# A change to a kernel

A Trainium2 kernel in Tile. Each change is traced through the code before it is run; then its result is given, and at the end why.

## The inputs

From the reference program:

~~~python
D_MODEL = 1024
BATCH = 1
SEQ = 512
DEPTH = 1
HEAD_DIM = 64
MOBA_HEADS = 8
SB_HEADS = 8
MOBA_WIDTH = MOBA_HEADS * HEAD_DIM
SB_WIDTH = SB_HEADS * HEAD_DIM
MOBA_BLOCK = 256
MOBA_TOPK = 3
MOBA_QCHUNK = 64
SB_QBLOCK = 128
ROPE_THETA = 10000.0
D_FF = 2816
CONV_WIDTH = 3
N_BRANCHES = 2
RMS_EPS = 1e-6
NEG = -1e30
IN_SIZES = (MOBA_WIDTH, MOBA_WIDTH, MOBA_WIDTH, SB_WIDTH, SB_WIDTH, SB_WIDTH, N_BRANCHES * D_MODEL)
IN_COLS = sum(IN_SIZES)
IN_SPLITS = tuple(int(s) for s in np.cumsum(IN_SIZES)[:-1])
kernel_name = "hybrid_moba_stickbreaking_convglu"
_drawn_inputs = setup_inputs
def setup_inputs(seed: int = 0) -> dict:
    key = jax.random.key(seed)
    ks = jax.random.split(key, 14)
    f32 = jnp.float32
    nrm = lambda k, shape, fan: jax.random.normal(k, shape, f32) * (fan ** -0.5)
    return {
        "x": jax.random.normal(ks[0], (BATCH, SEQ, D_MODEL), f32),
        "g_mix": 1.0 + 0.01 * jax.random.normal(ks[1], (DEPTH, D_MODEL), f32),
        "w_in": nrm(ks[2], (DEPTH, D_MODEL, IN_COLS), D_MODEL),
        "b_gate": 0.01 * jax.random.normal(ks[3], (DEPTH, N_BRANCHES * D_MODEL), f32),
        "w_branch_a": nrm(ks[4], (DEPTH, MOBA_WIDTH, D_MODEL), MOBA_WIDTH),
        "w_branch_b": nrm(ks[5], (DEPTH, SB_WIDTH, D_MODEL), SB_WIDTH),
        "w_out": nrm(ks[6], (DEPTH, D_MODEL, D_MODEL), D_MODEL),
        "g_ffn": 1.0 + 0.01 * jax.random.normal(ks[7], (DEPTH, D_MODEL), f32),
        "w_up": nrm(ks[8], (DEPTH, D_MODEL, 2 * D_FF), D_MODEL),
        "conv_w": nrm(ks[9], (DEPTH, CONV_WIDTH, 2 * D_FF), CONV_WIDTH),
        "conv_b": 0.01 * jax.random.normal(ks[10], (DEPTH, 2 * D_FF), f32),
        "w_down": nrm(ks[11], (DEPTH, D_FF, D_MODEL), D_FF),
        "g_final": 1.0 + 0.01 * jax.random.normal(ks[12], (D_MODEL,), f32),
    }
def setup_inputs(seed=0):
    import zlib
    import numpy as np
    out = dict(_drawn_inputs(seed))
    spreads = {}
    factors = {'g_mix': 8.0, 'b_gate': 30.934, 'g_ffn': 32.687, 'conv_b': 32.635, 'g_final': 33.324}
    for name, (base, spread) in spreads.items():
        noise = np.random.default_rng([zlib.crc32(name.encode()), seed]).standard_normal(out[name].shape)
        drawn = base * np.exp(spread * noise) if base else spread * noise
        out[name] = __import__('jax').numpy.asarray(drawn.astype(out[name].dtype))
    for name, factor in factors.items():
        out[name] = (out[name] * factor).astype(out[name].dtype)
    return out
~~~

## The kernel

This version passes the check below.

~~~python
from contextlib import ExitStack
import numpy as np
import concourse.bass as bass
import concourse.tile as tile
from concourse import mybir
from concourse._compat import with_exitstack
from concourse.masks import make_identity
F32 = mybir.dt.float32
F32R = mybir.dt.float32r
BF = mybir.dt.bfloat16
AF = mybir.ActivationFunctionType
OP = mybir.AluOpType
AX = mybir.AxisListType
PSUM = bass.MemoryType.PSUM
S = 512
D = 1024
KT = D // 128
QT = S // 128
FF = 2816
FT = FF // 128
EPS = 1e-6
NG = 3
NWARM = 8
LAST = 4
WORDER = ([(n, k) for n in ("qk0", "va") for k in range(4)] + [("vb", g, h) for g in range(2) for h in range(2)]
          + [("mqk", p, n) for p in (2, 3) for n in range(2)] + [("sqk", p, n) for p in range(4) for n in range(2)]
          + [("g", i, b) for i in range(KT) for b in range(2)] + [("ab", i) for i in range(KT)]
          + [("out", i) for i in range(KT)] + [("up", i, b) for i in range(FT) for b in range(2)]
          + [("down", k) for k in range(FT)])
WIDX = {k: i for i, k in enumerate(WORDER)}
NEG = -1e30
@with_exitstack
def trunk_layer(ctx: ExitStack, tc: tile.TileContext, xT: bass.AP, w: bass.AP, vec: bass.AP,
                gfin: bass.AP, trig: bass.AP, out: bass.AP):
    nc = tc.nc
    def pool(stack, name, bufs, space=None, side=None):
        kw = {}
        if space is not None:
            kw["space"] = space
        if side is not None:
            kw["side"] = side
        return stack.enter_context(tc.tile_pool(name=name, bufs=bufs, reuse_waits="tile", **kw))
    consts = pool(ctx, "consts", 1)
    wraw = pool(ctx, "wraw", 3)
    wsp = pool(ctx, "wsp", 3)
    def wload(key, pieces=1, dst=None, eng=None):
        raw = wraw.tile([128, 1024], F32, name="raw")
        hi = (dst or wsp).tile([128, 1024], F32R, name="whi")
        lo = (dst or wsp).tile([128, 1024], F32R, name="wlo")
        n = 1024 // pieces
        for i in range(pieces):
            sl = slice(i * n, (i + 1) * n)
            (eng if eng is not None and i < 2 else nc.sync).dma_start(raw[:, sl], w[WIDX[key]][:, sl])
            if eng is not None and i == 1:
                nc.scalar.preload_act_table_set("sqrt_and_others")
        for i in range(pieces):
            sl = slice(i * n, (i + 1) * n)
            nc.scalar.activation(hi[:, sl], raw[:, sl], AF.Copy)
            nc.vector.tensor_sub(lo[:, sl], raw[:, sl], hi[:, sl].bitcast(F32))
        return hi, lo
    def mm3(ps, a, b, start, stop):
        nc.tensor.matmul(ps, a[0], b[0], start=start, stop=False)
        nc.tensor.matmul(ps, a[0], b[1], start=False, stop=False)
        nc.tensor.matmul(ps, a[1], b[0], start=False, stop=stop)
    def blk(t, k, n=128):
        return t[0][:, k * n:(k + 1) * n], t[1][:, k * n:(k + 1) * n]
    nvec = vec.shape[1]
    vecs = consts.tile([128, nvec], F32, name="vecs")
    gffn = vecs[:, 0:8]
    bgate = vecs[:, 8:24]
    cw = vecs[:, 24:24 + 3 * 44].rearrange("p (i t) -> p i t", i=3)
    cb = vecs[:, 156:200]
    warmb = consts.tile([128, 512], BF, name="warmb")
    nc.vector.memset(warmb, 0.0)
    ident = consts.tile([128, 128], F32, name="ident")
    make_identity(nc, ident)
    identb = consts.tile([128, 128], BF, name="identb")
    nc.vector.tensor_copy(identb, ident)
    ones = consts.tile([128, 2], F32, name="ones")
    nc.vector.memset(ones, 1.0)
    mf = consts.tile([128, 128], F32, name="mf")
    nc.gpsimd.memset(mf, 0.0)
    nc.gpsimd.affine_select(out=mf, in_=mf, pattern=[[-1, 128]], compare_op=OP.is_ge, fill=NEG, base=0,
                            channel_multiplier=1)
    maskb = consts.tile([128, 128], BF, name="maskb")
    nc.vector.tensor_copy(maskb, mf)
    pad = pool(ctx, "pad", 1, side="right")
    padt = pad.tile([128, 72], F32, name="padt")
    nc.vector.memset(padt, 0.0)
    ysta = ExitStack()
    yp = pool(ysta, "yp", 1, side="right")
    yhl = {("a", p): yp.tile([128, 2, S], F32R, name=f"ya{p}") for p in range(4)}
    hp = pool(ysta, "hp", 1, side="right")
    xg = [hp.tile([128, 2, S], F32R, name=f"xg{k}") for k in range(KT)]
    rb = hp.tile([128, S], F32, name="rb")
    asta = ExitStack()
    vp = pool(asta, "vp", 1)
    vb = vp.tile([128, QT, 512], F32, name="vb")
    def rstd_cols(sq, psp, tag, name):
        ps = psp.tile([128, 512], F32, name=tag)
        for t in range(QT):
            nc.tensor.matmul(ps[:, 2 * t:2 * t + 2], sq[:, t * 128:(t + 1) * 128], ones, start=True, stop=True)
        v = consts.tile([128, QT], F32, name=name + "v")
        nc.vector.tensor_scalar(v, ps[:, 0:2 * QT:2], 1.0 / D, EPS, op0=OP.mult, op1=OP.add)
        return rsqrt(v, QT, name)
    def rsqrt(v, n, name):
        s = consts.tile([128, n], F32, name=name + "s")
        nc.scalar.activation(s, v, AF.Sqrt)
        r = consts.tile([128, n], F32, name=name + "r")
        nc.vector.reciprocal(r, s)
        t = consts.tile([128, n], F32, name=name + "t")
        nc.vector.tensor_mul(t, r, r)
        nc.vector.scalar_tensor_tensor(t, t, -0.5, v, op0=OP.mult, op1=OP.mult)
        nc.vector.scalar_tensor_tensor(r, t, 1.5, r, op0=OP.add, op1=OP.mult)
        return r
    def bcast_rows(r, psp, tag, dst):
        ps = psp.tile([128, 512], F32, name=tag)
        for t in range(QT):
            nc.tensor.transpose(ps[:, t * 128:(t + 1) * 128], r[:, t:t + 1].to_broadcast([128, 128]), ident)
        nc.vector.tensor_copy(dst, ps)
    psA = ExitStack()
    pmm = pool(psA, "pmm", 2, PSUM)
    hlp = pool(asta, "hlp", 2)
    st1 = ExitStack()
    xp = pool(st1, "xp", 6)
    swp0 = pool(st1, "swp0", 4)
    p1 = pool(st1, "p1", 1, PSUM)
    ssq = xp.tile([128, S], F32, name="ssq", bufs=1)
    qk0 = [p1.tile([128, S], F32, name=f"q{j}") for j in range(4)]
    warm = pmm.tile([128, 512], F32, name="mm")
    for _ in range(NWARM):
        nc.tensor.matmul(warm, warmb[:, :128], warmb, start=True, stop=True)
    xks = {}
    def square(k):
        sq = xp.tile([128, S], F32, name="sq", bufs=2)
        nc.scalar.activation(sq, xks[k][:, :S], AF.Square)
        if k == 0:
            nc.vector.tensor_copy(ssq, sq)
        else:
            nc.vector.tensor_add(ssq, ssq, sq)
    for k in range(KT):
        xk = xks[k] = xp.tile([128, S + 1], F32, name="xk")
        nc.sync.dma_start(xk, xT[k])
        if k % 2 == 0:
            w0 = wload(("qk0", k // 2), 4 if k == 0 else 2, eng=nc.scalar if k == 0 else None)
        if k == 1:
            nc.sync.dma_start(vecs, vec)
        gm = xk[:, S:]
        if k == 0:
            nc.vector.tensor_scalar(xg[k][:, 0], xk[:, :S], gm, None, op0=OP.mult)
        else:
            xgi = nc.scalar.activation(xg[k][:, 0], xk[:, :S], AF.Copy, scale=gm)
        nc.vector.scalar_tensor_tensor(xg[k][:, 1], xk[:, :S], gm, xg[k][:, 0].bitcast(F32),
                                       op0=OP.mult, op1=OP.subtract)
        if k >= 3:
            with tc.issue_after(xgi.ins):
                square(k - 3)
        if k == KT - 1:
            for j in range(k - 2, KT):
                square(j)
            r1 = rstd_cols(ssq, pmm, "mm", "n1")
        for n, (i, j) in enumerate(((0, 0), (0, 1), (1, 0))):
            for c in range(4):
                nc.tensor.matmul(qk0[c], w0[i][:, (k % 2) * 512 + c * 128:(k % 2) * 512 + (c + 1) * 128],
                                 xg[k][:, j], start=(k == 0 and n == 0), stop=(k == KT - 1 and n == 2))
    bcast_rows(r1, pmm, "mm", rb)
    def vproj_a():
        ps = [pool_.tile([128, S], F32, name=n) for pool_, n in ((pmm, "mm"), (pmm, "mm"), (p1, "v0"), (p1, "v1"))]
        for k in range(KT):
            if k % 2 == 0:
                wt = wload(("va", k // 2))
            for t in range(QT):
                a = (xg[k][:, 0, t * 128:(t + 1) * 128], xg[k][:, 1, t * 128:(t + 1) * 128])
                mm3(ps[t], a, blk(wt, k % 2, 512), k == 0, k == KT - 1)
        for t in range(QT):
            if t % 2:
                nc.scalar.activation(va[:, t], ps[t], AF.Copy, scale=r1[:, t:t + 1])
            else:
                nc.vector.tensor_scalar(va[:, t], ps[t], r1[:, t:t + 1], None, op0=OP.mult)
    def vproj_b(g):
        wt = tuple(wload(("vb", g, h)) for h in range(2))
        for t in range(QT):
            if t % 2 == 0:
                ps = pmm.tile([128, S], F32, name="mm")
            o = ps[:, (t % 2) * 256:(t % 2 + 1) * 256]
            for k in range(KT):
                a = (xg[k][:, 0, t * 128:(t + 1) * 128], xg[k][:, 1, t * 128:(t + 1) * 128])
                mm3(o, a, blk(wt[k // 4], k % 4, 256), k == 0, k == KT - 1)
            if t % 2:
                dst = vb[:, t - 1:t + 1, g * 256:(g + 1) * 256]
                nc.scalar.activation(dst[:, 0], ps[:, :256], AF.Copy, scale=r1[:, t - 1:t])
                nc.vector.tensor_scalar(dst[:, 1], o, r1[:, t:t + 1], None, op0=OP.mult)
    mst = ExitStack()
    mp = pool(mst, "mp", 1, side="right")
    va = mp.tile([128, QT, 512], F32, name="va")
    rt = pool(mst, "rt", 2, side="right")
    mqkp = pool(mst, "mqkp", 4, side="right")
    swp = pool(mst, "swp", 2, side="right")
    tg = mp.tile([128, 2, S], F32, name="tg")
    nc.sync.dma_start(tg, trig)
    for i in range(2):
        nc.vector.tensor_mul(tg[:, i], tg[:, i], rb)
    def proj(wt):
        ps = pmm.tile([128, S], F32, name="mm")
        for k in range(KT):
            mm3(ps, blk(wt, k), (xg[k][:, 0], xg[k][:, 1]), k == 0, k == KT - 1)
        return ps
    def split_out(hl, o):
        nc.scalar.activation(hl[:, 0], o, AF.Copy)
        nc.vector.tensor_sub(hl[:, 1], o, hl[:, 0].bitcast(F32))
    stk = {}
    mq = {}
    def moba_half(p, n, P, tmp):
        pc = tmp.tile([128, S], F32, name="pc")
        nc.scalar.activation(pc, P, AF.Copy, scale=(0.125, 1.0)[n])
        sw = tmp.tile([128, S], F32, name="sw")
        for r in range(0, 128, 32):
            nc.scalar.dma_start(sw[r:r + 32], pc[r ^ 32:(r ^ 32) + 32])
        m1 = rt.tile([128, S], F32, name="m1")
        nc.vector.tensor_mul(m1, pc, tg[:, 0])
        nc.vector.tensor_mul(sw, sw, tg[:, 1])
        nc.vector.tensor_add(m1, m1, sw)
        hl = mqkp.tile([128, 2, S], F32R, name=f"hl{n}")
        split_out(hl, m1)
        mq.setdefault(p, []).append(hl)
        if n:
            stk["a", p] = [(*mq[p], h * 64) for h in range(2)]
    def moba_qk(p):
        for n in range(2):
            moba_half(p, n, proj(wload(("mqk", p, n))), swp)
    def sb_qk(p):
        sc = {}
        for n, nm in enumerate(("q", "k")):
            ps = proj(wload(("sqk", p, n)))
            o = hlp.tile([128, S], F32, name="o")
            if nm == "q":
                nc.vector.scalar_tensor_tensor(o, ps, 0.125, rb, op0=OP.mult, op1=OP.mult)
            else:
                nc.vector.tensor_mul(o, ps, rb)
            sc[nm] = sqkp.tile([128, 2, S], F32R, name=f"hl{nm}")
            split_out(sc[nm], o)
        stk["b", p] = [(sc["q"], sc["k"], h * 64) for h in range(2)]
    UNITS = ((0, 1), (2,), (3,))
    def scores(br, p, seg):
        sc = psc.tile([128, 2, 512], F32, name="sc")
        if br == "a":
            for j, (qt, o, n) in enumerate(seg):
                for h in range(2):
                    nc.tensor.matmul(sc[:, h, o + n - 128:o + n], identb, maskb, start=j == 0, stop=False,
                                     skip_group_check=True)
        for qt, o, n in seg:
            for m, (c, d) in enumerate(((0, 0), (0, 1), (1, 0))):
                for h in range(2):
                    q, k, r0 = stk[br, p][h]
                    nc.tensor.matmul(sc[:, h, o:o + n], q[r0:r0 + 64, c, qt * 128:(qt + 1) * 128],
                                     k[r0:r0 + 64, d, :n], start=br == "b" and m == 0, stop=m == 2,
                                     skip_group_check=True)
        return sc
    def weights_a(sc, seg):
        st_ = att.tile([128, 2, 4], F32, name="st", bufs=4)
        a = att.tile([128, 2, 512], F32, name="a1")
        for j, (qt, o, n) in enumerate(seg):
            nc.vector.reduce_max(st_[:, 0, 2 * j:2 * j + 2], sc[:, :, o:o + n], axis=AX.X, negate=True)
        for j, (qt, o, n) in enumerate(seg):
            for h in range(2):
                i = 2 * j + h
                nc.scalar.activation(a[:, h, o:o + n], sc[:, h, o:o + n], AF.Exp, bias=st_[:, 0, i:i + 1],
                                     accum_out=st_[:, 1, i:i + 1])
        nc.vector.reciprocal(st_[:, 1, :2 * len(seg)], st_[:, 1, :2 * len(seg)])
        for j, (qt, o, n) in enumerate(seg):
            for h in range(2):
                i = 2 * j + h
                nc.vector.tensor_scalar(a[:, h, o:o + n], a[:, h, o:o + n], st_[:, 1, i:i + 1], None, op0=OP.mult)
        return a
    def weights_b(sc, seg):
        W = seg[-1][1] + seg[-1][2]
        s1 = att.tile([128, 2, 512], F32, name="a1")
        nc.scalar.activation(s1[:, :, :W], sc[:, :, :W], AF.Sigmoid, scale=-1.0)
        be = att.tile([128, 2, 512], F32, name="a2")
        nc.scalar.activation(be[:, :, :W], sc[:, :, :W], AF.Sigmoid)
        for z, fill in ((s1, 1.0), (be, 0.0)):
            for qt, o, n in seg:
                zz = z[:, :, o + n - 128:o + n]
                nc.gpsimd.affine_select(out=zz, in_=zz, pattern=[[0, 2], [-1, 128]], compare_op=OP.is_ge,
                                        fill=fill, base=-1, channel_multiplier=1)
        R = att.tile([128, 2, 514], F32, name="R", bufs=2)
        for j, (qt, o, n) in enumerate(seg):
            r0 = o + j
            nc.vector.memset(R[:, :, r0 + n:r0 + n + 1], 1.0)
            for h in range(2):
                z = s1[:, h, o:o + n]
                nc.vector.tensor_tensor_scan(R[:, h, r0:r0 + n][:, ::-1], z[:, ::-1], z, 1.0,
                                             op0=OP.mult, op1=OP.bypass)
            nc.vector.tensor_mul(be[:, :, o:o + n], be[:, :, o:o + n], R[:, :, r0 + 1:r0 + n + 1])
        return be
    def attend(br, pairs):
        v = va if br == "a" else vb
        aT = {p: atp.tile([128, 2, 10 * 128], F32, name="aT") for p in pairs}
        for u, qts in enumerate(UNITS):
            seg = []
            for qt in qts:
                seg.append((qt, sum(s[2] for s in seg), (qt + 1) * 128))
            W = seg[-1][1] + seg[-1][2]
            scs = [scores(br, p, seg) for p in pairs]
            ws = [(weights_a if br == "a" else weights_b)(sc, seg) for sc in scs]
            for p, a in zip(pairs, ws):
                tp = ptr.tile([128, 2, 512], F32, name="tp")
                for h in range(2):
                    for c in range(0, W, 128):
                        last = nc.tensor.transpose(tp[:, h, c:c + 128], a[:, h, c:c + 128], ident)
                o = seg[0][0] * (seg[0][0] + 1) // 2 * 128
                if br == "b" or u % 2:
                    nc.scalar.activation(aT[p][:, :, o:o + W], tp[:, :, :W], AF.Copy)
                else:
                    nc.vector.tensor_copy(aT[p][:, :, o:o + W], tp[:, :, :W])
        av = ptr.tile([128, 2, 512], F32, name="tp")
        with tc.issue_after(last.ins):
            for j, p in enumerate(pairs):
                for qt in range(QT):
                    o = qt * (qt + 1) // 2 * 128
                    for kb in range(qt + 1):
                        for h in range(2):
                            nc.tensor.matmul(av[h * 64:(h + 1) * 64, j, qt * 128:(qt + 1) * 128],
                                             v[:, kb, (2 * p + h) * 64:(2 * p + h + 1) * 64],
                                             aT[p][:, h, o + kb * 128:o + (kb + 1) * 128],
                                             start=(kb == 0), stop=(kb == qt))
        for j, p in enumerate(pairs):
            y = yhl[br, p]
            nc.scalar.activation(y[:, 0], av[:, j], AF.Copy)
            nc.vector.tensor_sub(y[:, 1], av[:, j], y[:, 0].bitcast(F32))
    for p in range(2):
        for n in range(2):
            moba_half(p, n, qk0[2 * n + p], swp0)
    vproj_a()
    st1.close()
    atp = pool(asta, "atp", 2)
    att = pool(asta, "att", 2)
    psc = pool(psA, "psc", 2, PSUM)
    ptr = pool(psA, "ptr", 1, PSUM)
    attend("a", (0, 1))
    moba_qk(2)
    moba_qk(3)
    attend("a", (2, 3))
    mst.close()
    ybp = pool(ysta, "ybp", 1, side="right")
    for p in range(4):
        yhl["b", p] = ybp.tile([128, 2, S], F32R, name=f"yb{p}")
    sqkp = pool(ysta, "sqkp", 4, side="right")
    gsig = pool(ysta, "gsig", 6, side="right")
    sb_qk(0)
    sb_qk(1)
    vproj_b(0)
    attend("b", (0, 1))
    sb_qk(2)
    sb_qk(3)
    vproj_b(1)
    attend("b", (2, 3))
    def gate(i, b):
        ps = proj(wload(("g", i, b)))
        g = gsig.tile([128, S], F32, name="g")
        nc.vector.tensor_mul(g, ps, rb)
        return g
    pend = {}
    def gates(i):
        pend[i] = []
        for b in range(2):
            g = gate(i, b)
            nc.scalar.activation(g, g, AF.Sigmoid, bias=bgate[:, b * 8 + i:b * 8 + i + 1])
            pend[i].append(g)
    gates(0)
    for i in range(1, NG):
        gates(i)
    psA.close()
    psB = ExitStack()
    pmm = pool(psB, "pmm2", 6, PSUM)
    ptr = pool(psB, "ptr2", 2, PSUM)
    asta.close()
    x1p = pool(ctx, "x1p", 1)
    mst = ExitStack()
    mpool = pool(mst, "mpool", 1)
    mhl = [mpool.tile([128, 2, S], F32R, name=f"m{k}") for k in range(KT)]
    x1T = [x1p.tile([128, S], F32, name=f"x1T{k}") for k in range(KT)]
    for k in range(KT):
        nc.sync.dma_start(x1T[k], xT[k][:, :S])
    mtp = pool(mst, "mtp", 2)
    for i in range(KT):
        if i >= NG:
            gates(i)
        wab = wload(("ab", i))
        g = pend[i]
        for b, br in enumerate("ab"):
            ps = pmm.tile([128, S], F32, name="mm")
            for p in range(4):
                mm3(ps, blk(wab, b * 4 + p), (yhl[br, p][:, 0], yhl[br, p][:, 1]), p == 0, p == 3)
            nc.vector.tensor_mul(g[b], g[b], ps)
        nc.vector.tensor_add(g[0], g[0], g[1])
        split_out(mhl[i], g[0])
    ysta.close()
    hst = ExitStack()
    x1s = pool(hst, "x1s", 1, side="right")
    h2 = [x1s.tile([128, 2, S], F32R, name=f"h2{k}") for k in range(KT)]
    ssq2 = mtp.tile([128, S], F32, name="ssq2", bufs=1)
    for i in range(KT):
        wo = wload(("out", i))
        ps = pmm.tile([128, S], F32, name="mm")
        for k in range(KT):
            mm3(ps, blk(wo, k), (mhl[k][:, 0], mhl[k][:, 1]), k == 0, k == KT - 1)
        nc.vector.tensor_add(x1T[i], x1T[i], ps)
        nc.scalar.activation(h2[i][:, 0], x1T[i], AF.Copy, scale=gffn[:, i:i + 1])
        nc.vector.scalar_tensor_tensor(h2[i][:, 1], x1T[i], gffn[:, i:i + 1], h2[i][:, 0].bitcast(F32),
                                       op0=OP.mult, op1=OP.subtract)
        sq = mtp.tile([128, S], F32, name="sq2")
        nc.scalar.activation(sq, x1T[i], AF.Square)
        if i == 0:
            nc.vector.tensor_copy(ssq2, sq)
        else:
            nc.vector.tensor_add(ssq2, ssq2, sq)
    rb2 = x1s.tile([128, S], F32, name="rb2")
    def norm2():
        r2 = rstd_cols(ssq2, ptr, "tp", "n2")
        bcast_rows(r2, ptr, "tp", rb2)
    upq = [(i, b) for i in range(FT) for b in range(2)]
    def up_mm():
        wt = wload(("up",) + upq.pop(0))
        ps = pmm.tile([128, S], F32, name="mm")
        for k in range(KT):
            mm3(ps, blk(wt, k), (h2[k][:, 0], h2[k][:, 1]), k == 0, k == KT - 1)
        return ps
    ups = [up_mm()]
    norm2()
    ups.append(up_mm())
    mst.close()
    gp = pool(ctx, "gp", 1)
    gT = [gp.tile([128, 2, S], F32R, name=f"gT{i}") for i in range(FT)]
    ust = ExitStack()
    up = pool(ust, "up", 2)
    for i in range(FT):
        uc = []
        for b in range(2):
            ps = ups.pop(0) if ups else up_mm()
            c = b * FT + i
            u = up.tile([128, S], F32, name=f"u{b}")
            nc.vector.tensor_mul(u, ps, rb2)
            t = up.tile([128, S], F32, name=f"t{b}")
            nc.scalar.activation(t, u, AF.Identity, bias=cb[:, c:c + 1], scale=cw[:, 2, c:c + 1])
            nc.vector.scalar_tensor_tensor(t[:, 1:], u[:, :S - 1], cw[:, 1, c:c + 1], t[:, 1:],
                                           op0=OP.mult, op1=OP.add)
            nc.vector.scalar_tensor_tensor(t[:, 2:], u[:, :S - 2], cw[:, 0, c:c + 1], t[:, 2:],
                                           op0=OP.mult, op1=OP.add)
            uc.append(t)
        nc.scalar.activation(uc[0], uc[0], AF.Silu)
        nc.vector.tensor_mul(uc[0], uc[0], uc[1])
        split_out(gT[i], uc[0])
    psB.close()
    ust.close()
    hst.close()
    fin = pool(ctx, "fin", 1, side="right")
    on = fin.tile([128, QT, D], F32, name="on")
    lastw = pool(ctx, "lastw", 2)
    with ExitStack() as st:
        pd = pool(st, "pd", 1, PSUM)
        acc = {(t, h): pd.tile([128, 512], F32, name=f"d{t}{h}") for t in range(QT) for h in range(2)}
        def down(t, k, wt):
            a = (gT[k][:, 0, t * 128:(t + 1) * 128], gT[k][:, 1, t * 128:(t + 1) * 128])
            for h in range(2):
                if k == 0:
                    for i in range(4):
                        nc.tensor.matmul(acc[t, h][:, i * 128:(i + 1) * 128],
                                         x1T[4 * h + i][:, t * 128:(t + 1) * 128], ident, is_transpose=True,
                                         start=i == 0, stop=False)
                mm3(acc[t, h], a, blk(wt, h, 512), False, False)
        for k in range(FT - LAST):
            wt = wload(("down", k))
            for t in range(QT):
                down(t, k, wt)
        gb = fin.tile([128, D], F32, name="gb")
        nc.sync.dma_start(gb, gfin[None, :].to_broadcast([128, D]))
        wl = [wload(("down", FT - LAST + j), dst=lastw if j >= LAST - 2 else None) for j in range(LAST)]
        junk = fin.tile([128, 512], F32, name="junk")
        for t in range(QT):
            o = on[:, t]
            fs = consts.tile([128, 3], F32, name=f"fs{t}")
            for h in range(2):
                sl = slice(h * 512, (h + 1) * 512)
                ps = acc[t, h]
                for j in range(LAST):
                    k = FT - LAST + j
                    a = (gT[k][:, 0, t * 128:(t + 1) * 128], gT[k][:, 1, t * 128:(t + 1) * 128])
                    mm3(ps, a, (wl[j][0][:, sl], wl[j][1][:, sl]), False, j == LAST - 1)
                nc.scalar.activation(junk, ps, AF.Square, accum_out=fs[:, h:h + 1])
                if h == 0:
                    nc.vector.tensor_mul(o[:, sl], ps, gb[:, sl])
            nc.vector.tensor_scalar(fs[:, 2:3], fs[:, 0:1], 1.0 / D, EPS, op0=OP.mult, op1=OP.add)
            nc.vector.scalar_tensor_tensor(fs[:, 2:3], fs[:, 1:2], 1.0 / D, fs[:, 2:3], op0=OP.mult, op1=OP.add)
            r = rsqrt(fs[:, 2:3], 1, f"f{t}")
            for h in range(2):
                sl = slice(h * 512, (h + 1) * 512)
                if h == 0:
                    nc.scalar.activation(o[:, sl], o[:, sl], AF.Copy, scale=r)
                else:
                    nc.vector.scalar_tensor_tensor(o[:, sl], acc[t, h], r, gb[:, sl], op0=OP.mult, op1=OP.mult)
                (nc.scalar if h == 0 else nc.sync).dma_start(out[0, t * 128:(t + 1) * 128, sl], o[:, sl])
def pack(w_in, w_a, w_b, w_out, w_up, w_down):
    def rows(m, c):
        return m[:, c].reshape(m.shape[0] // 128, 128, len(c)).transpose(1, 0, 2).reshape(128, -1)
    c128 = np.arange(128)
    t = {}
    first = np.concatenate([np.arange(256), 512 + np.arange(256)])
    for k in range(4):
        t["qk0", k] = rows(w_in[k * 256:(k + 1) * 256], first)
    for p in (2, 3):
        for n, base in enumerate((0, 512)):
            t["mqk", p, n] = rows(w_in, base + p * 128 + c128)
    for j in range(4):
        t["va", j] = rows(w_in[j * 256:(j + 1) * 256], 1024 + np.arange(512))
    for g in range(2):
        for h in range(2):
            t["vb", g, h] = rows(w_in[h * 512:(h + 1) * 512], 2560 + g * 256 + np.arange(256))
    for p in range(4):
        for n, base in enumerate((1536, 2048)):
            t["sqk", p, n] = rows(w_in, base + p * 128 + c128)
    for i in range(KT):
        for b in range(2):
            t["g", i, b] = rows(w_in, 3072 + b * 1024 + i * 128 + c128)
        t["ab", i] = np.concatenate([rows(w_a, i * 128 + c128), rows(w_b, i * 128 + c128)], axis=1)
        t["out", i] = rows(w_out, i * 128 + c128)
    for i in range(FT):
        for b in range(2):
            t["up", i, b] = rows(w_up, b * FF + i * 128 + c128)
        t["down", i] = w_down[i * 128:(i + 1) * 128]
    return np.ascontiguousarray(np.stack([t[k] for k in WORDER]))
def kernel(**inputs):
    import concourse.bacc as bacc
    from concourse.bass_utils import run_bass_kernel_spmd
    a = {k: np.asarray(v) for k, v in inputs.items()}
    w = pack(a["w_in"][0], a["w_branch_a"][0], a["w_branch_b"][0], a["w_out"][0], a["w_up"][0], a["w_down"][0])
    xT = np.ascontiguousarray(np.concatenate([a["x"][0].T, a["g_mix"][0][:, None]], axis=1)).reshape(KT, 128, S + 1)
    def colv(v):
        return v.reshape(-1, 128).T
    vec = np.ascontiguousarray(np.concatenate(
        [colv(a["g_ffn"][0]), colv(a["b_gate"][0])]
        + [colv(a["conv_w"][0, i]) for i in range(3)] + [colv(a["conv_b"][0])], axis=1))
    inv = (10000.0 ** (-np.arange(32, dtype=np.float32) / np.float32(32))).astype(np.float32)
    ang = np.tile(inv, 4)[:, None] * np.arange(S, dtype=np.float32)[None, :]
    sign = np.where(np.arange(128) % 64 < 32, -1, 1).astype(np.float32)[:, None]
    trig = np.ascontiguousarray(np.stack([np.cos(ang), sign * np.sin(ang)], axis=1).astype(np.float32))
    arrays = {"xT": xT, "w": w, "vec": vec, "gfin": np.ascontiguousarray(a["g_final"]), "trig": trig}
    nc = bacc.Bacc("TRN2", target_bir_lowering=False, num_devices=1)
    args = [nc.dram_tensor(n, v.shape, mybir.dt.from_np(v.dtype), kind="ExternalInput").ap() for n, v in arrays.items()]
    out = nc.dram_tensor("out", (1, S, D), F32, kind="ExternalOutput").ap()
    with tile.TileContext(nc, schedule_with_timeline_sim=True) as tc:
        trunk_layer(tc, *args, out)
    r = run_bass_kernel_spmd(nc, [arrays], core_ids=[0])
    return r.results[0]["out"]
~~~

## The check

Each version is built for the chip and then run in the instruction-level simulator with its race detector on. The run must end, and the outputs must be finite and agree with the reference within bounds. A version can fail by a data race, a semaphore race, a deadlock, NaN or inf, wrong values, a read of memory that it has not written, or a refusal by the build. The simulator fills memory that was never written with NaN and refuses most reads of bytes that still belong to an earlier tile. Tile gives a tile its slot at its first write; tiles of one tag take their slots in the order in which the code first writes them, while other ready work may be reordered; a deadlock over slots is found when the kernel is built.

## Change 1, to the kernel above

~~~diff
--- before.py
+++ after.py
@@ -20,7 +20,7 @@
 FT = FF // 128
 EPS = 1e-6
 NG = 3
-NWARM = 8
+NWARM = 32
 LAST = 4
 WORDER = ([(n, k) for n in ("qk0", "va") for k in range(4)] + [("vb", g, h) for g in range(2) for h in range(2)]
           + [("mqk", p, n) for p in (2, 3) for n in range(2)] + [("sqk", p, n) for p in range(4) for n in range(2)]
@@ -40,6 +40,7 @@
         if side is not None:
             kw["side"] = side
         return stack.enter_context(tc.tile_pool(name=name, bufs=bufs, reuse_waits="tile", **kw))
+    ctx.enter_context(tc.manual_schedule(engines={mybir.EngineType.PE}))
     consts = pool(ctx, "consts", 1)
     wraw = pool(ctx, "wraw", 3)
     wsp = pool(ctx, "wsp", 3)
@@ -50,8 +51,8 @@
         n = 1024 // pieces
         for i in range(pieces):
             sl = slice(i * n, (i + 1) * n)
-            (eng if eng is not None and i < 2 else nc.sync).dma_start(raw[:, sl], w[WIDX[key]][:, sl])
-            if eng is not None and i == 1:
+            (eng if eng is not None and i == 0 else nc.sync).dma_start(raw[:, sl], w[WIDX[key]][:, sl])
+            if eng is not None and i == 0:
                 nc.scalar.preload_act_table_set("sqrt_and_others")
         for i in range(pieces):
             sl = slice(i * n, (i + 1) * n)
@@ -70,7 +71,7 @@
     bgate = vecs[:, 8:24]
     cw = vecs[:, 24:24 + 3 * 44].rearrange("p (i t) -> p i t", i=3)
     cb = vecs[:, 156:200]
-    warmb = consts.tile([128, 512], BF, name="warmb")
+    warmb = consts.tile([128, 128], BF, name="warmb")
     nc.vector.memset(warmb, 0.0)
     ident = consts.tile([128, 128], F32, name="ident")
     make_identity(nc, ident)
@@ -120,7 +121,6 @@
         nc.vector.tensor_copy(dst, ps)
     psA = ExitStack()
     pmm = pool(psA, "pmm", 2, PSUM)
-    hlp = pool(asta, "hlp", 2)
     st1 = ExitStack()
     xp = pool(st1, "xp", 6)
     swp0 = pool(st1, "swp0", 4)
@@ -129,7 +129,7 @@
     qk0 = [p1.tile([128, S], F32, name=f"q{j}") for j in range(4)]
     warm = pmm.tile([128, 512], F32, name="mm")
     for _ in range(NWARM):
-        nc.tensor.matmul(warm, warmb[:, :128], warmb, start=True, stop=True)
+        nc.tensor.matmul(warm[:, :128], warmb, warmb, start=True, stop=True)
     xks = {}
     def square(k):
         sq = xp.tile([128, S], F32, name="sq", bufs=2)
@@ -165,7 +165,7 @@
                                  xg[k][:, j], start=(k == 0 and n == 0), stop=(k == KT - 1 and n == 2))
     bcast_rows(r1, pmm, "mm", rb)
     def vproj_a():
-        ps = [pool_.tile([128, S], F32, name=n) for pool_, n in ((pmm, "mm"), (pmm, "mm"), (p1, "v0"), (p1, "v1"))]
+        ps = [pool_.tile([128, S], F32, name=n) for pool_, n in ((p1, "v0"), (p1, "v1"), (pmm, "mm"), (pmm, "mm"))]
         for k in range(KT):
             if k % 2 == 0:
                 wt = wload(("va", k // 2))
@@ -177,6 +177,26 @@
                 nc.scalar.activation(va[:, t], ps[t], AF.Copy, scale=r1[:, t:t + 1])
             else:
                 nc.vector.tensor_scalar(va[:, t], ps[t], r1[:, t:t + 1], None, op0=OP.mult)
+    mqkp = pool(ysta, "mqkp", 4, side="right")
+    hlp = pool(ysta, "hlp", 2, side="right")
+    mst = ExitStack()
+    mp = pool(mst, "mp", 1, side="right")
+    va = mp.tile([128, QT, 512], F32, name="va")
+    rt = pool(mst, "rt", 2, side="right")
+    swp = pool(mst, "swp", 2, side="right")
+    tg = mp.tile([128, 2, S], F32, name="tg")
+    nc.sync.dma_start(tg, trig)
+    for i in range(2):
+        nc.vector.tensor_mul(tg[:, i], tg[:, i], rb)
+    def proj(key, use):
+        wt = wload(key)
+        ps = pmm.tile([128, S], F32, name="mm")
+        for k in range(KT):
+            mm3(ps, blk(wt, k), (xg[k][:, 0], xg[k][:, 1]), k == 0, k == KT - 1)
+            if k < KT - 1:
+                yield 1.0
+        use(ps)
+        yield 1.0
     def vproj_b(g):
         wt = tuple(wload(("vb", g, h)) for h in range(2))
         for t in range(QT):
@@ -186,25 +206,19 @@
             for k in range(KT):
                 a = (xg[k][:, 0, t * 128:(t + 1) * 128], xg[k][:, 1, t * 128:(t + 1) * 128])
                 mm3(o, a, blk(wt[k // 4], k % 4, 256), k == 0, k == KT - 1)
+                if k < KT - 1:
+                    yield 0.5
             if t % 2:
                 dst = vb[:, t - 1:t + 1, g * 256:(g + 1) * 256]
                 nc.scalar.activation(dst[:, 0], ps[:, :256], AF.Copy, scale=r1[:, t - 1:t])
                 nc.vector.tensor_scalar(dst[:, 1], o, r1[:, t:t + 1], None, op0=OP.mult)
-    mst = ExitStack()
-    mp = pool(mst, "mp", 1, side="right")
-    va = mp.tile([128, QT, 512], F32, name="va")
-    rt = pool(mst, "rt", 2, side="right")
-    mqkp = pool(mst, "mqkp", 4, side="right")
-    swp = pool(mst, "swp", 2, side="right")
-    tg = mp.tile([128, 2, S], F32, name="tg")
-    nc.sync.dma_start(tg, trig)
-    for i in range(2):
-        nc.vector.tensor_mul(tg[:, i], tg[:, i], rb)
-    def proj(wt):
-        ps = pmm.tile([128, S], F32, name="mm")
-        for k in range(KT):
-            mm3(ps, blk(wt, k), (xg[k][:, 0], xg[k][:, 1]), k == 0, k == KT - 1)
-        return ps
+            yield 0.5
+    def fill(n):
+        while n > 0 and fillers:
+            try:
+                n -= next(fillers[0])
+            except StopIteration:
+                fillers.pop(0)
     def split_out(hl, o):
         nc.scalar.activation(hl[:, 0], o, AF.Copy)
         nc.vector.tensor_sub(hl[:, 1], o, hl[:, 0].bitcast(F32))
@@ -227,35 +241,38 @@
             stk["a", p] = [(*mq[p], h * 64) for h in range(2)]
     def moba_qk(p):
         for n in range(2):
-            moba_half(p, n, proj(wload(("mqk", p, n))), swp)
+            yield from proj(("mqk", p, n), lambda ps: moba_half(p, n, ps, swp))
     def sb_qk(p):
         sc = {}
-        for n, nm in enumerate(("q", "k")):
-            ps = proj(wload(("sqk", p, n)))
+        def use(n, nm, ps):
             o = hlp.tile([128, S], F32, name="o")
             if nm == "q":
                 nc.vector.scalar_tensor_tensor(o, ps, 0.125, rb, op0=OP.mult, op1=OP.mult)
             else:
                 nc.vector.tensor_mul(o, ps, rb)
-            sc[nm] = sqkp.tile([128, 2, S], F32R, name=f"hl{nm}")
+            sc[nm] = mqkp.tile([128, 2, S], F32R, name=f"hl{n}")
             split_out(sc[nm], o)
+        for n, nm in enumerate(("q", "k")):
+            yield from proj(("sqk", p, n), lambda ps: use(n, nm, ps))
         stk["b", p] = [(sc["q"], sc["k"], h * 64) for h in range(2)]
     UNITS = ((0, 1), (2,), (3,))
-    def scores(br, p, seg):
-        sc = psc.tile([128, 2, 512], F32, name="sc")
+    def scores(br, pairs, seg):
+        scs = [psc.tile([128, 2, 512], F32, name="sc") for _ in pairs]
         if br == "a":
-            for j, (qt, o, n) in enumerate(seg):
-                for h in range(2):
-                    nc.tensor.matmul(sc[:, h, o + n - 128:o + n], identb, maskb, start=j == 0, stop=False,
-                                     skip_group_check=True)
-        for qt, o, n in seg:
-            for m, (c, d) in enumerate(((0, 0), (0, 1), (1, 0))):
-                for h in range(2):
-                    q, k, r0 = stk[br, p][h]
-                    nc.tensor.matmul(sc[:, h, o:o + n], q[r0:r0 + 64, c, qt * 128:(qt + 1) * 128],
-                                     k[r0:r0 + 64, d, :n], start=br == "b" and m == 0, stop=m == 2,
-                                     skip_group_check=True)
-        return sc
+            for sc in scs:
+                for j, (qt, o, n) in enumerate(seg):
+                    for h in range(2):
+                        nc.tensor.matmul(sc[:, h, o + n - 128:o + n], identb, maskb, start=j == 0, stop=False,
+                                         skip_group_check=True)
+        for p, sc in zip(pairs, scs):
+            for qt, o, n in seg:
+                for m, (c, d) in enumerate(((0, 0), (0, 1), (1, 0))):
+                    for h in range(2):
+                        q, k, r0 = stk[br, p][h]
+                        nc.tensor.matmul(sc[:, h, o:o + n], q[r0:r0 + 64, c, qt * 128:(qt + 1) * 128],
+                                         k[r0:r0 + 64, d, :n], start=br == "b" and m == 0, stop=m == 2,
+                                         skip_group_check=True)
+        return scs
     def weights_a(sc, seg):
         st_ = att.tile([128, 2, 4], F32, name="st", bufs=4)
         a = att.tile([128, 2, 512], F32, name="a1")
@@ -293,37 +310,48 @@
                                              op0=OP.mult, op1=OP.bypass)
             nc.vector.tensor_mul(be[:, :, o:o + n], be[:, :, o:o + n], R[:, :, r0 + 1:r0 + n + 1])
         return be
-    def attend(br, pairs):
+    SEGS = []
+    for qts in UNITS:
+        seg = []
+        for qt in qts:
+            seg.append((qt, sum(s[2] for s in seg), (qt + 1) * 128))
+        SEGS.append(seg)
+    def attend(br, pairs, gaps):
         v = va if br == "a" else vb
         aT = {p: atp.tile([128, 2, 10 * 128], F32, name="aT") for p in pairs}
-        for u, qts in enumerate(UNITS):
-            seg = []
-            for qt in qts:
-                seg.append((qt, sum(s[2] for s in seg), (qt + 1) * 128))
+        ws = {}
+        def score(u):
+            scs = scores(br, pairs, SEGS[u])
+            for p, sc in zip(pairs, scs):
+                ws[u, p] = (weights_a if br == "a" else weights_b)(sc, SEGS[u])
+        def turn(u, p):
+            seg = SEGS[u]
             W = seg[-1][1] + seg[-1][2]
-            scs = [scores(br, p, seg) for p in pairs]
-            ws = [(weights_a if br == "a" else weights_b)(sc, seg) for sc in scs]
-            for p, a in zip(pairs, ws):
-                tp = ptr.tile([128, 2, 512], F32, name="tp")
-                for h in range(2):
-                    for c in range(0, W, 128):
-                        last = nc.tensor.transpose(tp[:, h, c:c + 128], a[:, h, c:c + 128], ident)
-                o = seg[0][0] * (seg[0][0] + 1) // 2 * 128
-                if br == "b" or u % 2:
-                    nc.scalar.activation(aT[p][:, :, o:o + W], tp[:, :, :W], AF.Copy)
-                else:
-                    nc.vector.tensor_copy(aT[p][:, :, o:o + W], tp[:, :, :W])
+            a = ws[u, p]
+            tp = ptr.tile([128, 2, 512], F32, name="tp")
+            for h in range(2):
+                for c in range(0, W, 128):
+                    nc.tensor.transpose(tp[:, h, c:c + 128], a[:, h, c:c + 128], ident)
+            o = seg[0][0] * (seg[0][0] + 1) // 2 * 128
+            if br == "b" or u % 2:
+                nc.scalar.activation(aT[p][:, :, o:o + W], tp[:, :, :W], AF.Copy)
+            else:
+                nc.vector.tensor_copy(aT[p][:, :, o:o + W], tp[:, :, :W])
+        steps = [(score, 0), (score, 1)] + [(turn, 0, p) for p in pairs] + [(score, 2)]
+        steps += [(turn, u, p) for u in (1, 2) for p in pairs]
+        for (f, *args), gap in zip(steps, gaps):
+            f(*args)
+            fill(gap)
         av = ptr.tile([128, 2, 512], F32, name="tp")
-        with tc.issue_after(last.ins):
-            for j, p in enumerate(pairs):
-                for qt in range(QT):
-                    o = qt * (qt + 1) // 2 * 128
-                    for kb in range(qt + 1):
-                        for h in range(2):
-                            nc.tensor.matmul(av[h * 64:(h + 1) * 64, j, qt * 128:(qt + 1) * 128],
-                                             v[:, kb, (2 * p + h) * 64:(2 * p + h + 1) * 64],
-                                             aT[p][:, h, o + kb * 128:o + (kb + 1) * 128],
-                                             start=(kb == 0), stop=(kb == qt))
+        for j, p in enumerate(pairs):
+            for qt in range(QT):
+                o = qt * (qt + 1) // 2 * 128
+                for kb in range(qt + 1):
+                    for h in range(2):
+                        nc.tensor.matmul(av[h * 64:(h + 1) * 64, j, qt * 128:(qt + 1) * 128],
+                                         v[:, kb, (2 * p + h) * 64:(2 * p + h + 1) * 64],
+                                         aT[p][:, h, o + kb * 128:o + (kb + 1) * 128],
+                                         start=(kb == 0), stop=(kb == qt))
         for j, p in enumerate(pairs):
             y = yhl[br, p]
             nc.scalar.activation(y[:, 0], av[:, j], AF.Copy)
@@ -337,39 +365,31 @@
     att = pool(asta, "att", 2)
     psc = pool(psA, "psc", 2, PSUM)
     ptr = pool(psA, "ptr", 1, PSUM)
-    attend("a", (0, 1))
-    moba_qk(2)
-    moba_qk(3)
-    attend("a", (2, 3))
+    def gates(i):
+        pend[i] = []
+        def use(b, ps):
+            g = gsig.tile([128, S], F32, name="g")
+            nc.vector.tensor_mul(g, ps, rb)
+            nc.scalar.activation(g, g, AF.Sigmoid, bias=bgate[:, b * 8 + i:b * 8 + i + 1])
+            pend[i].append(g)
+        for b in range(2):
+            yield from proj(("g", i, b), lambda ps: use(b, ps))
+    pend = {}
+    fillers = [moba_qk(2), moba_qk(3), sb_qk(0), sb_qk(1), vproj_b(0), sb_qk(2), sb_qk(3), vproj_b(1)]
+    fillers += [gates(i) for i in range(NG)]
+    GAPS_A = (14, 0, 4, 6, 0, 4, 8, 4, 4)
+    GAPS_A2 = (10, 0, 3, 6, 0, 3, 6, 3, 3)
+    GAPS_B = (8, 4, 4, 4, 4, 4, 8, 4, 4)
+    attend("a", (0, 1), GAPS_A)
+    attend("a", (2, 3), GAPS_A2)
     mst.close()
     ybp = pool(ysta, "ybp", 1, side="right")
     for p in range(4):
         yhl["b", p] = ybp.tile([128, 2, S], F32R, name=f"yb{p}")
-    sqkp = pool(ysta, "sqkp", 4, side="right")
     gsig = pool(ysta, "gsig", 6, side="right")
-    sb_qk(0)
-    sb_qk(1)
-    vproj_b(0)
-    attend("b", (0, 1))
-    sb_qk(2)
-    sb_qk(3)
-    vproj_b(1)
-    attend("b", (2, 3))
-    def gate(i, b):
-        ps = proj(wload(("g", i, b)))
-        g = gsig.tile([128, S], F32, name="g")
-        nc.vector.tensor_mul(g, ps, rb)
-        return g
-    pend = {}
-    def gates(i):
-        pend[i] = []
-        for b in range(2):
-            g = gate(i, b)
-            nc.scalar.activation(g, g, AF.Sigmoid, bias=bgate[:, b * 8 + i:b * 8 + i + 1])
-            pend[i].append(g)
-    gates(0)
-    for i in range(1, NG):
-        gates(i)
+    attend("b", (0, 1), GAPS_B)
+    attend("b", (2, 3), GAPS_B)
+    fill(1000)
     psA.close()
     psB = ExitStack()
     pmm = pool(psB, "pmm2", 6, PSUM)
@@ -385,7 +405,8 @@
     mtp = pool(mst, "mtp", 2)
     for i in range(KT):
         if i >= NG:
-            gates(i)
+            fillers.append(gates(i))
+            fill(1000)
         wab = wload(("ab", i))
         g = pend[i]
         for b, br in enumerate("ab"):
~~~

### Trace

1. The hunks, in order.
- `NWARM` 8 to 32, with `warmb` cut from 512 to 128 bf16 columns; the warm matmuls write `warm[:, :128]`.
- `tc.manual_schedule(engines={PE})`: TensorE keeps code order, the other engines are still scheduled.
- `wload`: only piece 0 goes on the scalar queue, and the table preload follows it.
- `hlp` moves from `asta` (left) to `ysta` (right).
- `vproj_a`: `v0`, `v1` come first, the two `mm` tiles last.
- `mqkp` moves to `ysta`; `sqkp` is gone, and `sb_qk` uses `mqkp` tags `hl0`/`hl1`.
- `proj`, `vproj_b`, `moba_qk`, `sb_qk`, `gates` become generators driven by `fill`.
- `scores` takes both pairs; `attend` becomes nine steps with gaps and scores one unit ahead.
- `issue_after(last.ins)` is dropped; the mix loop appends `gates(i)` and fills.

2. Warm-up. `warm[:, :128]` takes K=128, M=128, N=128 from a memset `warmb`, all legal. No line reads `warm`, so its unwritten columns 128..511 are never seen. The `mm` order is warm, rstd, bcast, then two in `vproj_a`; the bcast tile takes warm's slot, which is free once the PE has written it.

3. Start order on the PE. At k=7 `rstd_cols` stands before the k=7 `qk0` matmuls, so the PE waits for `ssq`. Could `ssq` need a later matmul? It comes from `square`, which reads `xk` only, on ScalarE and VectorE. In `vproj_a` first writes run `v0`, `v1`, `mm`, `mm`; the first `mm` needs only earlier tiles evacuated. No cycle here.

4. Do the fillers arrive before their readers? Costs: `proj` is 7+1 = 8, so `moba_qk`, `sb_qk` and `gates` are 16 each; `vproj_b` is 4 × 8 × 0.5 = 16. Boundaries: moba 2 at 16, moba 3 at 32, sb 0 at 48, sb 1 at 64, vb 0 at 80, sb 2 at 96, sb 3 at 112, vb 1 at 128, three gates to 176.
- `GAPS_A` runs 14, 14, 18, 24, 24, 28, 36, 40, 44. Both moba fillers are done before attend a (2,3).
- `GAPS_A2` adds 34: 78. sb 0 and sb 1 are finished, but `vproj_b(0)` is short by 2.
- `GAPS_B` begins with 8, so vb 0 ends in the gap after `score(0)`. The first read of `vb` is the `av` matmul after all nine steps.
- The first `GAPS_B` sums to 44: 122, beyond 112. vb 1 ends 6 units into the next gap of 8, again before `av`.

There are nine steps and nine gaps, so `zip` cuts nothing.

5. `stk["b", p]` is assigned after the last yield, so a generator stopped exactly at its end would leave it unset. The stops that matter are 78 (against 64) and 122 (against 112); both resume the generator past the assignment. For moba, `stk["a", p]` is set in `moba_half`, before the last yield. The lambdas run inside the same loop trip, so `n` and `b` hold the right value. `gsig` is bound before 128 is reached.

6. `mqkp`, 4 slots per tag. moba 0..3 fill them; sb 0's q takes moba 0's slot at unit 40. `score(2)` of attend a (0,1) was issued at 24, so every reader precedes it on the PE. sb 1 reuses moba 1, likewise past. sb 2 (unit 88) and sb 3 reuse moba 2 and 3 inside attend b, after attend a (2,3). `swp`, `rt`, `tg` serve moba only, done at 32, before `mst.close()`.

7. `att` tag `a1` has 2 slots. `score(0)` takes both and `score(1)` asks for two more before `turn(0, p)` in the code. Does the PE stall on this? The `score(1)` matmuls need only `psc`, freed by unit 0's weights. The transposes of `turn(0)` need unit 0's weights and `tp`. They free `a1`, then unit 1's exps write. `score(2)` needs `psc` freed by unit 1's weights, whose slots come from both turns of unit 0, earlier on the PE. VectorE and ScalarE are not manual, so the turn copies may pass the waiting exps.

8. Branch b: `be` (`a2`) waits the same way; `s1` is freed by its scans and `R` by its multiply, both of which need only `be`. The four units of filler between `score(1)` and `turn(0, p)` need weights, `pmm`, `hlp` and free `mqkp` slots, none held by unit 1. `aT` of the second attend waits for `av` of the first, earlier on the PE.

9. PSUM. `pmm` 2 + `p1` 6 = 8 banks; later `pmm` 2 + `psc` 4 + `ptr` 2 = 8. Mask matmuls: j=0 starts and clears the bank's bits; j=1 overwrites columns 256..383; the scores then add where bits are set and overwrite elsewhere, as the Trainium skill states for a matmul without `first_mm`. The second pair's masks use other banks. A `vproj_b` bank holds two groups, one complete before the next starts, and interleaved fillers write other banks. Evacuations stay tile-tracked.

10. Pool nesting. The right side is pad, yp, hp, mqkp, hlp, then `mst`; `mst` closes before `ybp` and `gsig`. On the left, `st1` closes before `atp`. Last in, first out holds.

11. Space, since `hlp` now lives into the mix phase. Left bytes: consts 3392 (vecs 800, warmb 256, ident 512, identb 256, ones 32, mf 512, maskb 256, small columns 768), wraw 12288, wsp 24576, x1p 16384, mpool 32768, mtp 6144 = 95552. Right: pad 288, yp 16384, hp 34816, mqkp 32768, hlp 4096, ybp 16384, gsig 12288 = 117024. Total 212576. The Trainium skill gives about 208 KiB usable, about 212,800 bytes, leaving about 250 bytes. The old `warmb` would have exceeded it. Hidden constants are not printed, so this stays the tight place. Attend b: left 40256 + vb 8192 + atp 20480 + att 24768 = 93696, plus 117024 = 210720, which fits.

12. The mix loop: `gates(i)` for i=3 takes `g` slots of `pend[0]`, whose last reader is `split_out(mhl[0])`, issued earlier. `fill(1000)` drains all fillers before `psA.close()`, and `proj` then sees the rebound `pmm`. In the tail, the four last weights need two `wsp` and two `lastw` slots.

13. Weighing. No ordering, slot or value fault was found. The riskiest new access is the unit 1 weight write into `a1`, closed by `turn(0, p)` standing before `score(2)` in `steps`. The remaining doubt is a build refusal over about 250 bytes of SBUF. The forecast is a pass.

Verdict before the run: it passes the check (chance of passing: 77 in 100).

### Result

The version passed the check. It also gave the right result on a Trainium2 chip.

## Why change 1 passed

A near version read memory that it had not written, or went out of bounds:

~~~text
RuntimeError: Attempt to read data for sbuf tensor aT_600 (id: 92) accessed memory that's potentially conflicting with
  - xk_331 (line 142, id: 52)
~~~

From that version to this one:

~~~diff
--- before.py
+++ after.py
@@ -378,7 +378,7 @@
     fillers = [moba_qk(2), moba_qk(3), sb_qk(0), sb_qk(1), vproj_b(0), sb_qk(2), sb_qk(3), vproj_b(1)]
     fillers += [gates(i) for i in range(NG)]
-    GAPS_A = (14, 0, 4, 6, 4, 8, 4, 4)
-    GAPS_A2 = (10, 0, 3, 6, 3, 6, 3, 3)
-    GAPS_B = (9, 4, 4, 5, 4, 9, 5, 5)
+    GAPS_A = (14, 0, 4, 6, 0, 4, 8, 4, 4)
+    GAPS_A2 = (10, 0, 3, 6, 0, 3, 6, 3, 3)
+    GAPS_B = (8, 4, 4, 4, 4, 4, 8, 4, 4)
     attend("a", (0, 1), GAPS_A)
     attend("a", (2, 3), GAPS_A2)
~~~

It holds because each gap tuple has as many entries as `steps`. `steps` has nine: `(score, 0)`, `(score, 1)`, two turns, `(score, 2)`, then four turns. `for (f, *args), gap in zip(steps, gaps)` stops at the shorter list without an error, and `GAPS_A`, `GAPS_A2` and `GAPS_B` now hold nine numbers each.

The near version's tuples hold eight, and these gap tuples are all that differs. Its `zip` drops the ninth step, the `turn` of unit 2 for the second pair. That step alone writes `aT[p][:, :, o:o + W]` with o = 3·4/2·128 = 768 and W = 512, so columns 768 to 1279 of that `aT` stay unwritten. The `av` matmuls for qt = 3 read `aT[p][:, h, o + kb * 128:o + (kb + 1) * 128]` all the same; no other line reads `aT`, so one of them is the read refused. `atp` opens after `st1.close()`, which frees `xp`, so the bytes still belong to `xk`: the message names `aT_600` against `xk_331`. Filler timing is not the cause: the near gaps sum to 44, 34 and 45, so both score operands and `vb` would still come in time (not run).

The rule comes from the code (`zip`) and the check: most reads of bytes that still belong to an earlier tile are refused.

The trace in hindsight. The forecast was right. Step 4 decided it: "There are nine steps and nine gaps, so `zip` cuts nothing" is the very count that the near version breaks. One clause of step 8 is false: the scans do not need `be`, since `tensor_tensor_scan` reads `s1` and writes `R`, and of the two only the multiply reads `be`; the step's conclusion stands. Recounted: gap sums 44, 34, 44; filler positions 44, 78, 122 against ends 32, 64, 80, 112, 128; PSUM 8 banks before and after; `aT` 20480 bytes; 212576 of about 212,800 bytes, about 250 left. Step 13 ranked the `a1` slots as riskiest, while the near run shows the weaker spot was the length of the gap tuples. The pass settles two doubts for the build and simulator: the narrow margin in step 11, which rested on unprinted constants, and step 7's reliance on turn copies passing waiting exps. The chip's right result was reported separately.

To carry over. When a change drives work through `zip` over a step list and a hand-written tuning tuple, count both: a short tuple drops the last step silently, and the tile it would have filled is read unwritten.
